# A change to a kernel

A Trainium2 kernel in Tile. Each change is traced through the code before it is run; then its result is given, and at the end why.

## The inputs

From the reference program:

~~~python
D_MODEL = 1024
BATCH = 1
SEQ = 512
DEPTH = 1
CHUNK = 64
Q_BLOCK = 128
MEM_LEN = 256
HEAD_DIM = 64
BR_W = 512
N_BRANCH = 4
A_HEADS = BR_W // (2 * HEAD_DIM)
F_HEADS = BR_W // HEAD_DIM
CONV_W = BR_W
CONV_K = 31
SC_W = BR_W
SC_K = 3
IN_COLS = 3 * BR_W + (3 * BR_W + F_HEADS) + 2 * CONV_W + 3 * SC_W
X_HEADS = 4
X_HEAD_DIM = 128
X_W = X_HEADS * X_HEAD_DIM
D_FF = 2816
FFN_K = 3
EPS = 1e-6
kernel_name = "hybrid_parallel_gated_streaming_encoder"
_drawn_inputs = setup_inputs
def setup_inputs(seed: int = 0) -> dict:
    key = jax.random.key(seed)
    ks = iter(jax.random.split(key, 48))
    L, D = DEPTH, D_MODEL
    def nrm(shape, scale):
        return jax.random.normal(next(ks), shape, jnp.float32) * scale
    def gain(shape):
        return 1.0 + nrm(shape, 0.05)
    return {
        "x": nrm((BATCH, SEQ, D), 1.0),
        "mem": nrm((BATCH, MEM_LEN, D), 1.0),
        "norm_mix_pre": gain((L, D)),
        "norm_mix_post": gain((L, D)),
        "w_in": nrm((L, D, IN_COLS), D ** -0.5),
        "b_fgt": 2.0 + nrm((L, F_HEADS), 0.1),
        "lam_q1": nrm((L, HEAD_DIM), 0.1),
        "lam_k1": nrm((L, HEAD_DIM), 0.1),
        "lam_q2": nrm((L, HEAD_DIM), 0.1),
        "lam_k2": nrm((L, HEAD_DIM), 0.1),
        "diff_norm": gain((L, 2 * HEAD_DIM)),
        "b_glu": nrm((L, 2 * CONV_W), 0.02),
        "conv_dw": nrm((L, CONV_K, CONV_W), CONV_K ** -0.5),
        "conv_dw_b": nrm((L, CONV_W), 0.02),
        "conv_ln_g": gain((L, CONV_W)),
        "conv_ln_b": nrm((L, CONV_W), 0.02),
        "sc_w": nrm((L, SC_K, SC_W), SC_K ** -0.5),
        "w_branch": nrm((L, N_BRANCH, BR_W, D), BR_W ** -0.5),
        "w_gate": nrm((L, D, N_BRANCH * D), D ** -0.5),
        "b_gate": nrm((L, N_BRANCH * D), 0.02),
        "w_out": nrm((L, D, D), D ** -0.5),
        "norm_x_pre": gain((L, D)),
        "norm_x_post": gain((L, D)),
        "norm_mem": gain((L, D)),
        "w_xq": nrm((L, D, X_W), D ** -0.5),
        "w_xkv": nrm((L, D, 2 * X_W), D ** -0.5),
        "w_xo": nrm((L, X_W, D), X_W ** -0.5),
        "norm_ffn_pre": gain((L, D)),
        "norm_ffn_post": gain((L, D)),
        "w_up": nrm((L, D, 2 * D_FF), D ** -0.5),
        "ffn_dw": nrm((L, FFN_K, 2 * D_FF), FFN_K ** -0.5),
        "ffn_dw_b": nrm((L, 2 * D_FF), 0.02),
        "w_down": nrm((L, D_FF, D), D_FF ** -0.5),
    }
def setup_inputs(seed=0):
    import zlib
    import numpy as np
    out = dict(_drawn_inputs(seed))
    spreads = {}
    factors = {'b_fgt': 40.664,
     'lam_q1': 200.0,
     'lam_k2': 200.0,
     'b_glu': 7.569,
     'conv_dw_b': 4.499,
     'conv_ln_g': 2.99,
     'conv_ln_b': 8.0,
     'b_gate': 8.0,
     'ffn_dw_b': 4.171,
     'diff_norm': 3.879,
     'lam_k1': 8.0}
    for name, (base, spread) in spreads.items():
        noise = np.random.default_rng([zlib.crc32(name.encode()), seed]).standard_normal(out[name].shape)
        drawn = base * np.exp(spread * noise) if base else spread * noise
        out[name] = __import__('jax').numpy.asarray(drawn.astype(out[name].dtype))
    for name, factor in factors.items():
        out[name] = (out[name] * factor).astype(out[name].dtype)
    return out
~~~

## The kernel

This version passes the check below. Parts that the changes do not touch are left out, as marked.

~~~python
import math
from collections import deque
from contextlib import ExitStack
from types import SimpleNamespace
import concourse.bass as bass
import concourse.tile as tile
from concourse import mybir
from concourse._compat import with_exitstack
F32 = mybir.dt.float32
F32R = mybir.dt.float32r
AF = mybir.ActivationFunctionType
ALU = mybir.AluOpType
AX = mybir.AxisListType
PSUM = bass.MemoryType.PSUM
DRAM = bass.MemoryType.DRAM
P = 128
S = 512
D = 1024
NT = S // P
NK = D // P
BR = 512
HD = 64
MEM = 256
DFF = 2816
NF = DFF // P
EPS = 1e-6
# ... lines 27 to 32 stand in the diff
O_AQ, O_AK, O_AV, O_FQ, O_FK, O_FV, O_FG = 0, 512, 1024, 1536, 2048, 2560, 3072
O_CA, O_CG, O_SX, O_SB, O_SC = 3080, 3592, 4104, 4616, 5128
class Background:
    def __init__(self, rate, width):
        self.queue, self.rate, self.width = [], rate, width
        self.clock = self.last = self.credit = 0.0
    def add(self, gen, name):
        self.queue.append([name, gen, 0.0])
    def step(self, task):
        try:
            cost, wait = next(task[1])
        except StopIteration:
            self.queue.remove(task)
            return 0.0
        task[2] = self.clock + wait
        return cost
    def tick(self):
        self.credit = min(self.credit + (self.clock - self.last) * self.rate, 4.0)
        self.last = self.clock
        for task in list(self.queue[:self.width]):
            while self.credit > 0 and task in self.queue and task[2] <= self.clock:
                self.credit -= self.step(task)
    def drain(self, name, done=lambda: False):
        while not done() and any(t[0] == name for t in self.queue):
            for task in [t for t in self.queue if t[0] == name][:self.width]:
                self.step(task)
@with_exitstack
def hybrid_layer(ctx: ExitStack, tc: tile.TileContext, a: dict, out: bass.AP):
    nc = tc.nc
    V, A, G, PE, SP = nc.vector, nc.scalar, nc.gpsimd, nc.tensor, nc.sync
    gp = ctx.enter_context(tc.tile_pool(name="g", bufs=1))
    psum = ctx.enter_context(tc.tile_pool(name="ps", bufs=4, space=PSUM))
    dram = ctx.enter_context(tc.tile_pool(name="dr", bufs=1, space=DRAM))
    turn_of = SimpleNamespace(n=0, shared=True)
# ... lines 67 to 76 left out
    w_up, w_down = a["w_up"][0], a["w_down"][0]
    ident = gp.tile([P, P], F32, name="ident")
    G.memset(ident, 0.0)
    G.affine_select(out=ident, in_=ident, pattern=[[-1, P]], compare_op=ALU.not_equal, fill=1.0,
                    base=0, channel_multiplier=1)
    nhalf = gp.tile([P, 8], F32, name="nhalf")
    G.memset(nhalf[:, :4], -0.5)
    G.memset(nhalf[:, 4:], EPS)
# ... lines 85 to 104 left out
    def weights_tile(kind):
        i = w_used[kind]
        w_used[kind] += 1
        return w_tiles.pop((kind, i), None) or gp.tile([P, WB], F32R, tag=f"{kind}{i % 4}", name=kind)
    def split(ps, hi, lo, scale=None):
        if scale is None:
            A.copy(hi, ps)
            V.tensor_tensor(lo, ps, hi.bitcast(F32), ALU.subtract)
        else:
            A.activation(hi, ps, AF.Copy if isinstance(scale, float) else AF.Identity, scale=scale)
            V.scalar_tensor_tensor(lo, ps, scale, hi.bitcast(F32), ALU.mult, ALU.subtract)
    def same(ins):
        return ins
    def load_raw(src, shape, order=same, more=False):
        n = int(math.prod(shape[1:]))
        if more:
# ... lines 121 to 123 left out
            raw = ns.xr.pop(0)
            ns.xr.append(raw)
# ... lines 126 to 128 left out
        order(SP.dma_start(t.rearrange("p (k c) -> p k c", k=shape[1]) if len(shape) == 3 else t, src))
        return raw, shape
    def split_weights(raw, shape, low=V, order=same, shift=0):
# ... lines 132 to 139 left out
        low.tensor_tensor(lo, raw[:, :n], hi.bitcast(F32), ALU.subtract)
# ... lines 141 to 146 left out
    def run_blocks(jobs, ahead=3):
        jobs = iter(jobs)
        pending = []
        def fetch():
            while True:
                job = next(jobs, None)
                if job is None:
                    return
                if job[1] is None:
                    pending.append((job[0]() if callable(job[0]) else job[0] or (), job[2]))
                else:
                    pending.append((load_weights(*job[:2], *job[3:]), job[2]))
                if job[0] is not None:
                    return
        for _ in range(ahead):
            fetch()
        while pending:
            if pending[0][0]:
                fetch()
            w, body = pending.pop(0)
# ... lines 167 to 185 left out
    def by_pass(ps, w, act, sl):
        hi, lo = w
        nk = hi.shape[1]
        for h in range(2):
            ks = range(h * nk // 2, (h + 1) * nk // 2)
            for i, (w_p, x_p) in enumerate(((hi, act[0]), (lo, act[0]), (hi, act[1]))):
                for k in ks:
                    matmul(ps[:, sl], w_p[:, k, :], x_p[:, k, sl], i == k == 0, i == 2 and k == nk - 1)
    def rstd_of(pool, parts, n=1, late=False):
        m = pool.tile([P, n], F32, tag="st_m", name="st_m", bufs=4)
        r = pool.tile([P, n], F32, tag="st_r", name="st_r", bufs=4)
        G.tensor_tensor(m, parts[0], eps[:, :n], ALU.add)
        for i, part in enumerate(parts[1:], 2):
            (V if late and i == len(parts) else G).tensor_tensor(m, m, part, ALU.add)
        G.tensor_tensor(r, m, nhalf[:, :n], ALU.pow)
        return r
    def normed(pool, x_t, gain, y_t, ends=None):
        ms = pool.tile([P, 1], F32, tag="st_s", name="st_s", bufs=4)
        A.activation(y_t, x_t, AF.Square, scale=1.0 / math.sqrt(D), accum_out=ms)
        r = rstd_of(pool, [ms])
        n = D // len(gain)
        for i, g in enumerate(gain):
            end = V.scalar_tensor_tensor(y_t[:, i * n:(i + 1) * n], x_t[:, i * n:(i + 1) * n], r, g, ALU.mult, ALU.mult)
        if ends is not None:
            ends.append(end.ins)
# ... lines 211 to 221 left out
    def new_ht():
        if ht_tiles:
            return ht_tiles.pop(0), ht_tiles.pop(0)
# ... lines 225 to 242 left out
    gain_src = m2bp.tile([1, D], F32, tag="y8b", name="gain_src", bufs=2)
    keep(A.dma_start(gain_src, a["norm_mix_pre"]))
    gain_row = m1p.tile([P, D], F32, tag="pth", name="gain_row", bufs=2)
    keep(G.memset(gain_row[:, 512:], 0.0))
# ... lines 247 to 253 left out
    xs = m1p.tile([P, NT, D], F32, tag="v", name="xs")
    space(m1p, "gap11", LINE - 64)
    for t in range(2):
        keep(SP.dma_start(xs[:, t], x_d[t * P:(t + 1) * P, :]))
    raw_a = [e4() for _ in range(2)]
    mask_a = gp.tile([P, S], F32, name="mask_a")
    G.memset(mask_a, 0.0)
    G.memset(mask_a[0:HD, S - HD:S], BIG)
    for i in range(2):
        keep(SP.dma_start(blocks4(raw_a[i]), first_cols(O_CA, 4 * i)[0]))
    raw_g = [load_raw(*first_cols(O_CG, 4 * i), keep) for i in range(2)]
    for t in range(2, NT):
        keep(SP.dma_start(xs[:, t], x_d[t * P:(t + 1) * P, :]))
# ... lines 267 to 280 left out
    for i, plan in enumerate(plans):
        r_t = m1p.tile([P, P], F32, tag="fbias" if i == 2 else "ck", name=f"rows{i}", bufs=2)
        n = 0
        for name, src, cnt in plan:
            tc.keep_in_program_order(SP.dma_start(r_t[n:n + cnt, :], src))
            where[name] = (i, n)
            n += cnt
        rows.append((r_t, n))
    gain = [bank("sc"), bank("sc")]
    glu = [bank("mm") for _ in range(2)]
    def busy(n):
        keep(PE.matmul(glu[0][:, :n], ones, rest[:, 0, :n], start=True, stop=True))
    for _ in range(3):
# ... lines 294 to 297 left out
    for t in range(2):
        y_t = m1p.tile([P, D], F32, tag="ptl", name="nt", bufs=2)
        parts = [m1p.tile([P, 1], F32, tag=f"st_s{i}", name=f"st_s{i}", bufs=2) for i in range(2)]
        keep(A.activation(y_t[:, :512], xs[:, t, :512], AF.Square, scale=1.0 / math.sqrt(D), accum_out=parts[0]))
        keep(V.tensor_tensor_reduce(y_t[:, 512:], xs[:, t, 512:], xs[:, t, 512:], scale=1.0 / D, scalar=0.0,
                                    op0=ALU.mult, op1=ALU.add, accum_out=parts[1]))
        y01.append(y_t)
        m = m1p.tile([P, 1], F32, tag="st_m", name="st_m", bufs=4)
        r01.append(m1p.tile([P, 1], F32, tag="st_r", name="st_r", bufs=4))
        keep(V.scalar_tensor_tensor(m, parts[1], EPS, parts[0], ALU.add, ALU.add))
        keep(G.tensor_tensor(r01[t], m, nhalf[:, :1], ALU.pow))
    for _ in range(3):
        busy(256)
    wa = [m1p.tile([P, 6 * S], F32R, tag="qk", name="wa", bufs=2)[:, HALF_SHIFT:HALF_SHIFT + 4 * S].rearrange(
        "p (a b) -> p a b", a=4) for _ in range(2)]
# ... lines 313 to 316 left out
    def low_a(i, h):
        keep(G.tensor_tensor(wa[i][:, 2 + h], raw_a[i][:, h], wa[i][:, h].bitcast(F32), ALU.subtract))
# ... lines 319 to 330 left out
    def low(t, half):
        keep(V.tensor_tensor(place(t, half, 1), turned[t, half].rearrange("p (k c) -> p k c", k=4),
                             place(t, half, 0).bitcast(F32), ALU.subtract))
# ... lines 334 to 369 left out
    casts = []
    w_g = [split_weights(*raw, V, lambda ins: casts.append(keep(ins)), HALF_SHIFT) for raw in raw_g]
    glu.extend(bank("av") for _ in range(2))
    for i in range(2):
        for p in range(3):
            first_half(i, p, w_g[i], glu[2:])
            if p == 2 - 2 * i:
                with tc.issue_after(casts[-1].ins):
                    y_t = normed(m1p, xs[:, 2 + i], gain, m1p.tile([P, D], F32, tag="ptl", name="nt", bufs=2))
                to_channels(y_t, ht, 2 + i)
    def pc(name, j=0, n=1):
        i, base = where[name]
        return par[i][:, base + j:base + j + n]
    def to_columns():
        for i, (r_t, n) in enumerate(rows):
            ps = bank("tr")
            transpose(ps[:, :n], r_t[:n, :], n)
            t = gp.tile([P, P], F32, name=f"par{i}")
            V.tensor_copy(t[:, :n], ps[:, :n])
            par.append(t)
    def scaled(name, n, factor):
        t = small[f"s_{name}"]
        V.tensor_scalar(t, pc(name, 0, n), factor, None, ALU.mult)
        return t
    half = {}
    def finish_init():
        to_columns()
        half["glu"] = scaled("b_glu", 8, 0.5)
        half["gate"] = scaled("b_gate", 32, 0.5)
        half["ln_g"] = scaled("ln_g", 4, 0.5)
        half["ln_b"] = scaled("ln_b", 4, 0.5)
        half["dn"] = scaled("dn", 1, 1.0 - LAMBDA_INIT)
    lam, bfg = small["lam"], small["bfg"]
    class Sums:
# ... lines 404 to 423 stand in the diff
            return {(0, 0): (self.w[rows[0], :S], t2), (0, 1): (t1, t3), (1, 0): (self.w[rows[1], :],),
                    (1, 1): (n4,)}[phase, job]
    def load_parts(raw, parts):
        c = 0
        for x in parts:
            SP.dma_start(raw[:, c:c + x.shape[1]], x)
            c += x.shape[1]
    def activation_sums(x, z, eng):
        eng.tensor_tensor(x[:, 2], x[:, 1], z[:, 1], ALU.add)
        eng.tensor_tensor(x[:, 3], x[:, 0], x[:, 1], ALU.subtract)
        eng.tensor_tensor(x[:, 1], x[:, 2], x[:, 0], ALU.subtract)
        eng.tensor_tensor(z[:, 2], z[:, 0], x[:, 1], ALU.subtract)
    SEVEN = {(0, 0): (("M1", 0), ("M6", 1)), (0, 1): (("M5", 2), ("M7", 3)),
             (1, 0): (("M2", 0), ("M3", 2)), (1, 1): (("M4", 1),)}
    def seven_banks(phase):
        names = (("M2", "sc"), ("M3", "tr"), ("M4", "mm")) if phase else (("M1", "sc"), ("M6", "tr"), ("M5", "mm"),
                                                                         ("M7", "av"))
        return {name: [bank(tag) for _ in range(2)] for name, tag in names}
    def y8(dtype=F32R):
        return m2p.tile([P, 4, S], dtype, tag="y8", name="y8", bufs=2)
    def y8b(dtype=F32R):
        return m2bp.tile([P, 4, S], dtype, tag="y8b", name="y8b", bufs=2)
    acc = [m2p.tile([P, S], F32, tag=f"acc{m}", name=f"acc{m}") for m in range(NK)]
    y = {}
    def taps(dst, src, w, n):
        for k in range(n - 1):
            s = n - 1 - k
            ins = V.scalar_tensor_tensor(dst[:, s:], src[:, :S - s], w(k), dst[:, s:], ALU.mult, ALU.add)
        return ins
    conv_u, conv_y = y8(F32), y8(F32)
    def c_jobs():
        st = {}
        def done(j, part, ps):
            if part == 0:
# ... lines 458 to 460 left out
            e = st.pop(j)
# ... lines 462 to 485 left out
    def lam_task():
        keep(G.dma_start(bfg, a["b_fgt"][0].partition_broadcast(P)))
        e = e4()
        vec = e[:, 0, :6 * HD].rearrange("p (i c) -> p i c", i=6)
        for i in range(2):
            G.dma_start(vec[:, i, :], a[f"lam_q{i + 1}"][0].partition_broadcast(P))
            G.dma_start(vec[:, 2 + i, :], a[f"lam_k{i + 1}"][0].partition_broadcast(P))
# ... lines 493 to 496 left out
        V.tensor_tensor(lam, prods[:, 0:1], prods[:, 1:2], ALU.subtract)
# ... lines 498 to 501 left out
    def conv_task(j):
# ... lines 503 to 507 left out
        for k in range(n - 1):
# ... lines 509 to 511 left out
            if k == n - 2:
                conv_ends.append(ins.ins)
# ... lines 514 to 516 left out
    def turn(dst, src, n, between, name, blocks_first=False):
        t = dram.tile([P, n * P], F32, name=name)
# ... lines 519 to 523 left out
        G.dma_start(t, between)
        yield 0.0, 4.0
        form = t.rearrange("(i r) (b x) -> b r i x", r=32, b=4)
        for b in range(4):
            G.dma_start(dst[b * 32:b * 32 + 32].rearrange("r (i x) -> r i x", i=4), form[b])
        yield 0.0, 5.0
    def conv_norm_task():
        xn = m1p.tile([P, 6, S], F32, tag="qk", name="xn", bufs=2)
        tok, chan = (dram.tile([P, NT * S], F32, name=n) for n in ("conv_tok", "conv_chan"))
        yield 0.0, 2.0
        while len(conv_ends) < 4:
# ... lines 535 to 539 left out
        G.dma_start(tok, conv_u.rearrange("p j c -> p (j c)"))
        yield 0.0, 4.0
        form = tok.rearrange("(a r) (b x) -> b r a x", r=32, b=4)
        for b in range(4):
            G.dma_start(xn[b * 32:b * 32 + 32, :4], form[b])
# ... lines 545 to 547 left out
        for t in range(NT):
# ... lines 549 to 553 left out
            V.tensor_scalar(tokens[:, t], tokens[:, t], mv[:, 0:1], r, ALU.subtract, ALU.mult)
# ... lines 555 to 558 left out
        G.dma_start(chan, conv_y.rearrange("p j c -> p (j c)"))
        yield 0.0, 4.0
        while "d" in y:
# ... lines 562 to 564 left out
        for a_ in range(4):
            G.dma_start(xn[a_ * 32:a_ * 32 + 32], form[a_])
# ... lines 567 to 569 left out
        y["c"] = (y8(), y8())
        for j in range(4):
            after = ((O_AQ, 0), (O_AK, 0), (O_AQ, 1), (O_AK, 1))[j]
            while after not in qk_ends:
# ... lines 574 to 607 left out
    def v_jobs(c0, dst):
        st = {}
        for kb in range(4):
            def body(hi, lo, kb=kb):
                if kb == 0:
                    st["ps"] = [bank() for _ in range(NT)]
                if kb == 3:
                    v = m1p.tile([P, 2, NT, BR], F32R, tag="v", name="v")
                    dst.append((v[:, 0], v[:, 1]))
# ... lines 617 to 625 left out
    def qk_jobs(cq, ck, j, then, tag=None):
        st = {}
        rows = (slice(0, HD), slice(HD, P))
        def body_q(hi, lo):
            qk = st["qk"] = m1p.tile([P, 6, S], F32R, tag="qk", name="qk", bufs=2)
            for c, r in enumerate(rows):
                G.memset(qk[rows[1 - c], 4 + c].bitcast(F32), 0.0)
            ps = bank(tag)
            channel_major(ps, (hi, lo), ht)
            for c, r in enumerate(rows):
                copy = A.copy(qk[r, c], ps[r])
                low = V.tensor_tensor(qk[rows[1 - c], c], ps[r], qk[r, c].bitcast(F32), ALU.subtract)
            qk_ends[cq, j] = copy.ins, low.ins
        def body_k(hi, lo):
# ... lines 640 to 642 left out
            for c, r in enumerate(rows):
                A.copy(qk[r, 2 + c], ps[r])
                copy = A.copy(qk[rows[1 - c], 2 + c], ps[r])
                low = V.tensor_tensor(qk[r, 4 + c], ps[r], qk[r, 2 + c].bitcast(F32), ALU.subtract)
            qk_ends[ck, j] = copy.ins, low.ins
            then(qk)
# ... lines 649 to 660 left out
    def values(ps, terms, pt, half):
        n = 2 * half + 2
        for kt in range(n):
            q0 = P if kt == n - 1 else 0
            passes = terms(kt)
            for i, (v, p) in enumerate(passes):
# ... lines 667 to 674 left out
    def a_task(h, qk, v):
        es, pt, av = {}, None, None
        for step in range(6):
# ... lines 678 to 683 left out
            if 1 <= step <= 4:
                if step in (1, 3):
                    pt = pt_tiles()
                to_keys_major(es.pop(step - 1)[:, 0], step, pt[0], pt[1], (step - 1) % 2)
                cost += 0.1 + 0.15 * step
            if step < 4:
# ... lines 690 to 706 left out
                V.scalar_tensor_tensor(e[:, 0, :w], e[:, 0, :w], st[:, 6:7], e[:, 1, :w], ALU.mult,
                                       ALU.subtract)
# ... lines 709 to 716 left out
        yield from turn(x, o, NT, sq, f"head_tok{h}")
# ... lines 718 to 727 left out
        yield from turn(o, x, NT, sq, f"head_chan{h}", True)
        heads_at[h] = "turned"
        while h == 3 and (O_FK, 1) not in qk_ends:
# ... lines 731 to 740 left out
    crows = dram.tile([8, S], F32, name="crows")
    cq = small["cq"].rearrange("p (t h) -> p t h", t=NT)
    def vf_jobs(dst):
        ps, held = {}, []
        groups = ((0, 256), (256, 520))
        def products(kb, tokens):
            hi, lo = held[kb]
            for t in tokens:
                sl = slice(t * P, (t + 1) * P)
                for k in range(2):
                    kk = kb * 2 + k
                    for g, (c0, c1) in enumerate(groups):
                        mm3(ps[t, g][:, :c1 - c0], ht[0][:, kk, sl], ht[1][:, kk, sl], hi[:, k, c0:c1],
                            lo[:, k, c0:c1], kk == 0, kk == NK - 1)
        def done(t):
            for g in range(2):
                hs = slice(4 * g, 4 * g + 4)
                split(ps[t, g][:, :256].rearrange("p (h c) -> p h c", h=4), dst[0][:, t, hs, 0], dst[0][:, t, hs, 1])
            V.tensor_copy(dst[1][:, t], ps[t, 1][:, 256:264])
        for kb in range(4):
            def body(hi, lo, kb=kb):
                held.append((hi, lo))
                if kb == 0:
                    ps.update({(t, g): bank(("mm", "sc")[g]) for t in range(2) for g in range(2)})
                if kb == 3:
                    bg.drain("a3", lambda: heads_at[3] == "values")
                products(kb, (0, 1))
                if kb < 3:
                    return
                dst.append(m1p.tile([P, NT, 8, 2, HD], F32R, tag="v", name="v"))
                dst.append(small["fz_raw"].rearrange("p (t h) -> p t h", t=NT))
                done(0)
                done(1)
                bg.tick()
                for t in range(2, 4):
                    ps.update({(t, g): bank((("av", "tr"), ("mm", "sc"))[t - 2][g]) for g in range(2)})
                    for b in range(4):
                        products(b, (t,))
                        if b % 2:
                            bg.tick()
                    done(t)
                forget_gates(dst[1])
            yield *cols(w_in, O_FV, BR + 8, kb * 2, 2), body
    def forget_gates(z_raw):
# ... lines 785 to 793 left out
        V.tensor_tensor(z, z, d, ALU.subtract)
        V.tensor_scalar(d, u, -1.0, None, ALU.add)
        V.tensor_tensor(d, e, d, ALU.subtract)
        V.reciprocal(u, u)
        V.tensor_tensor(d, d, u, ALU.mult)
        V.tensor_tensor(z, z, d, ALU.subtract)
        row = e4()
        rz = e4()
        G.memset(rz[:8, 1], 1.0)
# ... lines 803 to 807 left out
        G.dma_start(crows, row[:8, 0])
# ... lines 809 to 813 left out
    def f_task(p, qk, v):
        f_steps[p] = 0
        while f_steps[p - 1] < 4:
            yield 0.0, 0.5
        ck = []
        for j in range(2):
            t = m1p.tile([P, S], F32, tag="ck", name="ck", bufs=2)
            G.dma_start(t, crows[2 * p + j:2 * p + j + 1, :].rearrange("a s -> (a s)").partition_broadcast(P))
            ck.append(t)
        yield 0.0, 2.0
        while p == 0 and ((O_FK, 1) not in qk_ends or heads_at[3] != "done"):
            yield 0.0, 0.5
        es, pts, av = {}, None, None
        for step in range(6):
# ... lines 828 to 833 left out
            while step == 1 and f_steps[p - 1] < 6:
# ... lines 835 to 837 left out
            if 1 <= step <= 4:
                if step in (1, 3):
                    pts = [pt_tiles() for _ in range(2)]
                e = es.pop(step - 1)
# ... lines 842 to 844 left out
            if step < 4:
# ... lines 846 to 848 left out
                for j in range(2):
                    head = 2 * p + j
                    bias = m1p.tile([P, S], F32, tag="fbias", name="fbias", bufs=2)
                    G.tensor_scalar(bias[:, :w], ck[j][:, :w], -1.0, cq[:, qt, head:head + 1],
                                    ALU.mult, ALU.add)
                    G.affine_select(out=bias[:, w - P:w], in_=bias[:, w - P:w], pattern=[[-1, P]],
# ... lines 855 to 870 left out
        if "f" not in y:
            y["f"] = (y8(), y8())
        e = e4()
        for j in range(2):
            A.copy(e[0:HD, j], av[j][HD:P])
            V.tensor_tensor(e[j * HD:(j + 1) * HD, 0], av[j][0:HD], e[0:HD, j], ALU.add)
        split(e[:, 0], y["f"][0][:, p], y["f"][1][:, p])
        yield 1.8, 0.0
    first_branch = 3
    def gate_blocks(n, key, dst=lambda m: acc[m], last=None):
        for m0 in range(0, NK, 2):
            st = {}
            def body_g(hi, lo, m, st=st):
                ps = bank()
                channel_major(ps, (hi, lo), ht)
                e = m2p.tile([P, S], F32, tag="ge", name="ge", bufs=2)
                A.activation(e, ps, AF.Tanh, bias=half["gate"][:, n * 8 + m:n * 8 + m + 1], scale=0.5)
                st[m] = e
            def body_b(hi, lo, m0=m0, st=st):
                for i in range(2):
                    m = m0 + i
                    ps = bank()
                    channel_major(ps, (hi[:, :, i * P:(i + 1) * P], lo[:, :, i * P:(i + 1) * P]), y[key])
                    e = st[m]
                    if n == first_branch:
                        V.scalar_tensor_tensor(acc[m], e, 1.0, ps, ALU.add, ALU.mult)
                    else:
                        V.scalar_tensor_tensor(e, e, 1.0, ps, ALU.add, ALU.mult)
                        V.tensor_tensor(dst(m), acc[m], e, ALU.add)
                    if last is not None:
                        last(m)
            for i in range(2):
                yield *cols(w_gate, n * D + (m0 + i) * P), lambda hi, lo, m=m0 + i, f=body_g: f(hi, lo, m)
            yield *cols(w_branch[n], m0 * P, 2 * P, 0, 4), body_b
    va, vf = [], []
    ns = SimpleNamespace()
    def then(f):
# ... lines 908 to 913 stand in the diff
        yield from d_jobs()
        yield then(lambda: bg.add(conv_norm_task(), "conv"))
        wide = m1p.tile([P, NT, D], F32, tag="v", name="wide")
        free = iter([wide[:, i] for i in (0, 1, 2, 3) * 2])
        ns.out_sums = out_sums = Sums(w_out, NK // 2, lambda: next(free), SP, "out_sums")
        steps = {5: (out_sums.load, 0), 6: (out_sums.load, 1), 9: (out_sums.add, 0), 10: (out_sums.store, 0),
                 11: (out_sums.add, 1)}
        for i, job in enumerate(gate_blocks(3, "d")):
            yield job
            if i in steps:
                yield then(lambda f=steps[i]: f[0](f[1]))
        yield then(lambda: y.pop("d"))
        vj = v_jobs(O_AV, va)
        yield then(lambda: (out_sums.store(1), out_sums.load(2), out_sums.load(3)) and None)
        for f, q in ((out_sums.add, 2), (out_sums.add, 3)):
            yield next(vj)
            yield then(lambda f=f, q=q: f(q))
            yield then(lambda q=q: out_sums.store(q))
        yield from vj
        gc = gate_blocks(2, "c")
        for h, n in enumerate((0, 2, 4, 6)):
            yield from qk_jobs(O_AQ, O_AK, h, lambda qk, h=h: bg.add(a_task(h, qk, va), "a3" if h == 3 else "a"))
            if n == 0:
                yield share(False)
            if n:
                yield then(lambda: bg.drain("conv"))
            for _ in range(n):
# ... lines 941 to 955 stand in the diff
            tc.swap_default_side()
        pool = tc.tile_pool(name=name, bufs=1, reuse_waits="tile")
        handle = pool.__enter__()
        if right:
            tc.swap_default_side()
        return pool, handle
    def close(pool):
        pool.__exit__(None, None, None)
    def stage(tag, name):
        return ns.xm.tile([P, D], F32, tag=tag, name=name)
    def open_last_branch():
        close(m1)
        close(m2b)
        ns.xm_, ns.xm = new_pool("xm", True)
        ns.mt = (ns.xm.tile([P, NK, MEM], F32R, tag="mth", name="mth"),
                 ns.xm.tile([P, NK, MEM], F32R, tag="mtl", name="mtl"))
        ns.kx = (ns.xm.tile([P, 4, MEM], F32R, name="kxh"), ns.xm.tile([P, 4, MEM], F32R, name="kxl"))
        ns.gain = stage("s0", "g_mem")
        G.dma_start(ns.gain, a["norm_mem"][0].partition_broadcast(P))
        bg.add(mem_task(), "mem")
        ns.mix_, ns.mixp = new_pool("mix", True)
        ns.mix, ns.mix_parts, ns.wide = {}, {}, None
        qa = [mix_tile("qa0", 4)]
        hl = [[mix_tile(f"m{i}{q}", 4, F32R) for i in range(2)] for q in range(NK // 2)]
        qa.append(mix_tile("qa1", 4))
        ns.mix_a, ns.mix_b, ns.mix_hl = qa, mix_tile("qb", 12), hl
    def mix_tile(tag, n, dtype=F32):
        return ns.mixp.tile([P, n, S // 2], dtype, tag=tag, name="mix")
    def mix_place(m):
        if m % 2 == 0:
            q = m // 2
            ns.mix[q] = (ns.mix_a.pop(0) if ns.mix_a else mix_tile(f"qa{q % 2}", 4)), ns.mix_b[:, 3 * q:3 * q + 3]
        return ns.mix[m // 2][m % 2][:, 0:2].rearrange("p a b -> p (a b)")
    def mix_done(m):
# ... lines 990 to 997 left out
        ns.mix_parts[phase, q] = hi, lo
    def mem_task():
        for t in range(2):
            m_t = stage("s1", "m_t")
            G.dma_start(m_t, mem_d[t * P:(t + 1) * P, :])
# ... lines 1003 to 1006 left out
            yield from turn(y_t, y_t, NK, m_t, f"mem_chan{t}")
# ... lines 1008 to 1019 left out
    def vx_jobs():
        st = {}
        for kb in range(4):
            def body(hi, lo, kb=kb):
                if kb == 0:
                    st["ps"] = [bank() for _ in range(2)]
# ... lines 1026 to 1037 left out
    def last_branch_jobs():
        yield then(open_last_branch)
        gf = gate_blocks(1, "f", mix_place, mix_done)
        yield next(gf)
        yield next(gf)
        yield share(True)
        yield from gf
    def half_norm(ps, gain, dst, i):
# ... lines 1046 to 1048 left out
        A.activation(junk, ps, AF.Square, scale=1.0 / math.sqrt(D), accum_out=ms)
        V.tensor_tensor(dst[:, sl], ps, gain[:, sl], ALU.mult)
        return ms
    def norm_task(t, ms, scaled, src, gain, act):
# ... lines 1053 to 1058 left out
        else:
            SP.dma_start(ns.kept[t * P:(t + 1) * P, :], ns.out[t])
        y_t = normed(ns.work, ns.out[t], [gain], ns.work.tile([P, D], F32, tag="nt", name="nt", bufs=2), ns.normed)
# ... lines 1062 to 1069 left out
    def load_x(t):
        if t < NT:
            ns.x[t] = ns.work.tile([P, D], F32, tag="xin", name="xin", bufs=2)
            G.dma_start(ns.x[t], x_d[t * P:(t + 1) * P, :])
    def open_mix_out():
        close(m2)
        ns.res_, resp = new_pool("res", False)
        ns.xr, ns.normed = None, []
        ns.res = resp
        ns.out = [resp.tile([P, D], F32, name=f"res{t}") for t in range(NT)]
        ns.work_, ns.work = new_pool("work", False)
        ns.mix_u = ns.work.tile([P, 2, S], F32, tag="mix_u", name="mix_u")
        ns.wide = gp.tile([P, NK // 2, D], F32, tag="hth", name="wide")
        ns.post, ns.pre = stage("s0", "g_post"), stage("s1", "g_pre")
        G.dma_start(ns.post, a["norm_mix_post"][0].partition_broadcast(P))
        G.dma_start(ns.pre, a["norm_x_pre"][0].partition_broadcast(P))
        ns.x = {}
        load_x(0)
        load_x(1)
    def mix_out_jobs():
# ... lines 1090 to 1093 left out
        raws, banks, held, ms = [], {}, [], {}
        cuts = [slice(i * S, (i + 1) * S) for i in range(2)]
        def load(n):
            while len(raws) < min(n, len(jobs)):
                phase, q, job = jobs[len(raws)]
                if ns.wide is None:
                    raw = gp.tile([P, WB], F32, tag="wr", name="wr", bufs=2)[:, :D]
                else:
                    raw = ns.wide[:, len(raws) % 4]
                parts = ns.out_sums.parts(phase, job, q)
                load_parts(raw, parts + ns.out_sums.parts(phase, job, q + 1) if len(parts) == 1 and job else parts)
                raws.append(raw)
        def weights(n):
            phase, q, job = jobs[n]
            load(n + 1 if ns.wide is None else n + 3)
            hi, lo = weights_tile("wh")[:, :D], weights_tile("wl")[:, :D]
            split(raws[n], hi, lo)
            return [(hi[:, c], lo[:, c]) for c in cuts],
        def products(n, ws, name=None, tokens=range(2)):
            phase, q, job = jobs[n]
            todo = [(m, a, q, w) for (m, a), w in zip(SEVEN[phase, job], ws)]
            if (phase, job) == (1, 1):
                todo = [(m, a, q + i, w) for m, a, *_ in todo for i, w in enumerate(ws)]
# ... lines 1117 to 1124 left out
        def square(t, i, x):
            ms[t, i] = ns.work.tile([P, 1], F32, tag=f"pm{i}", name=f"pm{i}", bufs=4)
            junk = ns.work.tile([P, 512], F32, tag="junk", name="junk", bufs=2)
            A.activation(junk, x, AF.Square, scale=1.0 / math.sqrt(D), accum_out=ms[t, i])
# ... lines 1129 to 1145 left out
        def ends():
            for name, t, token, i in (("M2", 0, 0, 0), ("M3", 0, 0, 1), ("M2", 1, 1, 0), ("M3", 1, 1, 1),
                                      ("M4", 0, 2, 0), ("M4", 1, 3, 0)):
                for n, ws in held:
# ... lines 1150 to 1159 left out
        def body(n, ws):
# ... lines 1161 to 1163 left out
            if n >= len(jobs) - 3:
                held.append((n, ws))
# ... lines 1166 to 1178 left out
        ns.xp_, ns.xp = new_pool("xp", True)
        ns.xq = (ns.xp.tile([P, 4, S], F32R, tag="xqh", name="xqh"), ns.xp.tile([P, 4, S], F32R, tag="xql", name="xql"))
        ns.plain = None
        ns.pt = {}
        ns.xp_gap = True
    def cross_task(h, half):
# ... lines 1185 to 1201 left out
        while half == 1 and (h, 0) in ns.pt:
# ... lines 1203 to 1209 left out
        ns.pt[h, half] = pt
# ... lines 1211 to 1213 left out
    def xq_jobs():
        held = []
        for h in range(4):
            def body(hi, lo, h=h):
                held.append((hi, lo))
                def part(h, half):
                    sl = slice(half * 256, (half + 1) * 256)
                    ps = bank()
                    (channel_major if h else by_pass)(ps, held[h], ns.hx, sl)
# ... lines 1223 to 1233 left out
    def cross_values(half):
        bg.drain(f"x{half}")
        for j in range(2):
            ps = bank()
            for i in range(2):
                h = 2 * j + i
                pt = ns.pt.pop((h, half))
# ... lines 1241 to 1248 left out
    def open_cross_out():
        ns.ox = (ns.xm.tile([P, 4, S], F32R, tag="mth", name="oxh"),
                 ns.xm.tile([P, 4, S], F32R, tag="mtl", name="oxl"))
        ns.post, ns.pre = stage("s0", "g_post2"), stage("s1", "g_pre2")
        G.dma_start(ns.post, a["norm_x_post"][0].partition_broadcast(P))
        G.dma_start(ns.pre, a["norm_ffn_pre"][0].partition_broadcast(P))
        ns.hf = new_ht()
        ns.kept = dram.tile([S, D], F32, name="kept")
    def cross_out_jobs():
        held = []
        for b in range(4):
            def body(hi, lo, b=b):
                held.append((hi, lo))
                if b < 3:
                    return
                for t in range(NT):
# ... lines 1265 to 1267 left out
                    ms, o = [], ns.work.tile([P, D], F32, tag="xin", name="o", bufs=2)
                    for half in range(2):
                        ps = bank()
                        for k in range(4):
                            wh, wl = held[half * 2 + k // 2]
                            mm3(ps, ns.ox[0][:, k, sl], ns.ox[1][:, k, sl], wh[:, k % 2], wl[:, k % 2],
                                k == 0, k == 3)
                        ms.append(half_norm(ps, ns.post, o, half))
# ... lines 1276 to 1279 left out
    def open_ffn():
# ... lines 1281 to 1285 left out
        ns.fp_, ns.fp = new_pool("ffn", False)
        ns.work = ns.fp
        ns.quart = [quart(q) for q in range(NF // 2 - 1)]
# ... lines 1289 to 1292 left out
    def ring(dtype=F32, name="dw"):
        return ns.fp.tile([P, D], dtype, tag="dw", name=name, bufs=7)
    def token_terms():
        b11, b12, b21, b22 = (ns.plain[k][:, :, i * S // 2:(i + 1) * S // 2] for k in range(2) for i in range(2))
        ns.terms = t1, t2, t3, t4 = [term_tile(i) for i in range(4)]
        V.tensor_tensor(t1, b12, b11, ALU.subtract)
        V.tensor_tensor(t2, b22, t1, ALU.subtract)
        V.tensor_tensor(t3, b22, b12, ALU.subtract)
        V.tensor_tensor(t4, b21, t2, ALU.subtract)
    def split_terms():
        for i, places in enumerate(((4, 5), (6, 7), (0, 1), (2, None))):
# ... lines 1304 to 1306 left out
    def quart_sums(n, behind):
        if ns.quart_sums is None:
            ns.quart_terms, ns.quart_sums = [], []
        for q in range(len(ns.quart_sums), min(n, NF // 2)):
            x = ns.quart[q]
            if q < 10:
                if q % 2 == 0:
                    ns.quart_terms.append(term_tile((3, 6, 7, 0, 1)[q // 2]))
                two = ns.quart_terms[q // 2][:, q % 2 * 2:q % 2 * 2 + 2]
            else:
                two = ns.fp.tile([P, S], F32, tag="s4", name="two").rearrange("p (a b) -> p a b", a=2)
            with tc.issue_after(behind):
                V.tensor_tensor(two[:, 0], x[:, 1], x[:, 3], ALU.add)
                V.tensor_tensor(two[:, 1], x[:, 0], x[:, 1], ALU.subtract)
            V.tensor_tensor(x[:, 1], two[:, 0], x[:, 0], ALU.subtract)
            ns.quart_sums.append(two.rearrange("p a b -> p (a b)"))
    def quart(q, dtype=F32):
        return ns.fp.tile([P, 4, S // 2], dtype, tag=f"qa{q}", name="qa")
    def up_jobs():
        st, held = {}, []
        seven = SEVEN_AT
        raws = {}
        def first_and_taps(c, j, i, src):
            ch = i * NF + j
            st["first"] = A.activation(c[:, i], src, AF.Identity, bias=pc("fb", ch), scale=pc("fdw2", ch)).ins
            st["taps"] = taps(c[:, i], src, lambda k: pc("fdw01", k * 44 + ch), 3).ins
        def gated(c, j):
            if j == NF - 2:
                ns.quart.append(quart(j // 2))
            A.activation(c[:, 0], c[:, 0], AF.Silu)
            V.tensor_tensor(ns.quart[j // 2][:, j % 2 * 2:j % 2 * 2 + 2].rearrange("p a b -> p (a b)"), c[:, 0],
                            c[:, 1], ALU.mult)
        def done(j, i, ps):
            if i == 0:
                st[j] = ns.fp.tile([P, 2, S], F32, tag="c", name="c", bufs=2)
            first_and_taps(st[j], j, i, ps)
# ... lines 1343 to 1352 stand in the diff
                    yield ns.sums.load, q + 2
        steps = sums()
        ns.quart_sums = None
        def step(n=1):
            for _ in range(n):
                f, q = next(steps, (None, None))
                if f == ns.sums.add:
                    with tc.issue_after(st["taps"]):
                        f(q)
                elif f is not None:
                    f(q)
        def half_sums(ps, w, ks):
            hi, lo = w
            for k in ks:
                mm3(ps, hi[:, k], lo[:, k], ns.hf[0][:, k], ns.hf[1][:, k], k == 0, k == NK - 1)
        def plain(j, i):
            return cols(w_up, i * DFF + j * P)
        def load_pair(j):
            if j in seven:
                raws[j] = [ring(name="wg"), ring(name="wv")]
                for i, raw in enumerate(raws[j]):
                    SP.dma_start(raw.rearrange("p (k c) -> p k c", k=NK), plain(j, i)[0])
        def seven_jobs(j):
            n, tok = j + 1, [slice(i * S // 2, (i + 1) * S // 2) for i in range(2)]
            w, x, kept = {}, {}, {}
            old = lambda k, t: [h[:, 4 * k:4 * k + 4, tok[t]] for h in ns.hf]
            def weights(name, raw):
                hi, lo = split_weights(raw, [P, NK, P], V, same, HALF_SHIFT)
                for i, m in enumerate(name):
                    w[m] = hi[:, 4 * i:4 * i + 4], lo[:, 4 * i:4 * i + 4]
                return ()
            def product(ps, name, b, first=True):
                hi, lo = w[name]
                for k in range(4):
                    for i, (w_p, x_p) in enumerate(((hi, b[0]), (hi, b[1]), (lo, b[0]))):
                        matmul(ps[:, :S // 2], w_p[:, k], x_p[:, k], first and i == k == 0, i == 2 and k == 3,
                               not first)
            def add(dst, ps):
                V.tensor_tensor(dst, dst, ps[:, :S // 2], ALU.add)
            def first_weights():
                g, v = raws[j]
                su, s4 = kept["su"], kept["s4"] = ring(name="su"), ns.fp.tile([P, S], F32, tag="s4", name="s4")
# ... lines 1395 to 1397 left out
                V.tensor_tensor(su[:, S:], su[:, :S], g[:, :S], ALU.subtract)
                V.tensor_tensor(v[:, :S], g[:, :S], v[:, :S], ALU.subtract)
                V.tensor_tensor(s4, g[:, S:], su[:, S:], ALU.subtract)
# ... lines 1401 to 1405 left out
            def third_weights():
                weights(("S3", "A22"), raws.pop(j)[1])
# ... lines 1408 to 1412 left out
            def first(_):
# ... lines 1414 to 1423 left out
            def second(_):
# ... lines 1425 to 1427 left out
            def third(_):
# ... lines 1429 to 1455 left out
        def plain_jobs(j):
            for i in range(2):
                def body(hi, lo, i=i):
# ... lines 1459 to 1475 left out
                    held.append((j, i, ps, (hi, lo)))
                    if (j, i) == (1, 1):
                        open_ffn()
                        for m, n, ps, w in held:
# ... lines 1480 to 1484 left out
        while j < NF:
            yield from (seven_jobs if j in seven else plain_jobs)(j)
            j += 2 if j in seven else 1
        for f, q in steps:
            yield then(lambda f=f, q=q: f(q))
    def down_jobs():
        pairs, hold, half = NF // 2, 4, S
        order = [(phase, q) for phase in range(2) for q in range(pairs)]
        raws, parts, held, banks = [], {}, [], {}
        def load(n):
            while len(raws) < min(n, 2 * len(order)):
                (phase, q), job = order[len(raws) // 2], len(raws) % 2
                raw = ring()
                load_parts(raw, ns.sums.parts(phase, job, q))
                raws.append(raw)
        def split_to(hi, lo, x):
            A.copy(hi, x)
            parts["low"] = V.tensor_tensor(lo, x, hi.bitcast(F32), ALU.subtract).ins
        def load_post():
            ns.post = term_tile(5).rearrange("p a b -> p (a b)")
            G.dma_start(ns.post, a["norm_ffn_post"][0].partition_broadcast(P))
        def reload():
            ns.out = [term_tile(t).rearrange("p a b -> p (a b)") for t in range(NT)]
            for t in range(NT):
                SP.dma_start(ns.out[t], ns.kept[t * P:(t + 1) * P, :])
        def activations(phase, q):
            if (phase, q) == (0, 0):
                hi, lo = (gp.tile([P, WB], F32R, tag="wr", name="wr", bufs=2) for _ in range(2))
            elif (phase, q) == (1, pairs - 1):
                hi, lo = (ns.fp.tile([P, D], F32R, tag=f"qa{i}", name="a3") for i in range(2))
            else:
# ... lines 1516 to 1519 left out
                hi, lo = slot[:, :D], slot[:, D:]
# ... lines 1521 to 1523 left out
            if phase:
                new = ns.fp.tile([P, S], F32, tag="s4l", name="one")[:, :S // 2]
                V.tensor_tensor(new, x[:, 2], x[:, 1], ALU.subtract)
# ... lines 1527 to 1533 left out
        def weights(phase, q, job):
            n = 2 * (phase * pairs + q) + job
            load(n + 3)
# ... lines 1537 to 1539 left out
            if (phase, job) == (1, 1):
                both = ns.fp.tile([P, D], F32R, tag=f"qa{q - 1}", name="n4") if q else ring(F32R, "n4")
# ... lines 1542 to 1544 left out
            if (phase, q) == (1, pairs - 1):
                hi, lo = (ring(F32R, "dwr") for _ in range(2))
            else:
                hi, lo = weights_tile("wh")[:, :D], weights_tile("wl")[:, :D]
# ... lines 1549 to 1558 left out
        def square(x, i, pieces=1):
            n, ms = S // pieces, []
            for c in range(pieces):
                ms.append(ns.fp.tile([P, 1], F32, tag=f"pm{i}", name=f"pm{i}", bufs=4))
                A.activation(ns.fp.tile([P, S], F32, tag="s4h", name="junk")[:, :n], x[:, c * n:(c + 1) * n], AF.Square,
                             scale=1.0 / math.sqrt(D), accum_out=ms[c])
# ... lines 1565 to 1567 left out
        def middle(job):
            if job == 0:
                m1 = gp.tile([P, WB], F32, tag="wr", name="wr", bufs=2)
                parts["m1"] = m1[:, :D].rearrange("p (t c) -> p t c", t=2)
# ... lines 1572 to 1595 left out
        def finish(t, halves, r):
            for i in halves:
                o = halves[i]
                n = S // 2 if (t, i) == (1, 1) else S
                for c in range(0, S, n):
                    d = slice(i * S + c, i * S + c + n)
                    V.scalar_tensor_tensor(o[:, c:c + n], o[:, c:c + n], r, ns.out[t][:, d], ALU.mult, ALU.add)
                    (A if n < S and c else SP).dma_start(out[t * P:(t + 1) * P, d], o[:, c:c + n])
                yield
        def ends():
            m1, u, z7, z = (parts[n] for n in ("m1", "u", "z7", "z"))
            waiting = None
            def whole(name, t, x, pieces=1):
                for c in range(pieces):
                    cut = slice(c * S // pieces, (c + 1) * S // pieces)
                    ps = bank("av") if c else None
                    for q, job, ws in held:
# ... lines 1613 to 1617 left out
                    else:
                        V.tensor_tensor(x, x, banks[name][t], ALU.add)
                        if pieces == 2:
                            next(waiting)
                return x
            spare = [ring(name="o") for _ in range(2)]
            spare.append(gp.tile([P, WB], F32, tag="wr", name="wr", bufs=2)[:, :D])
            with tc.manual_schedule(engines={e.engine for e in (PE, V, A, G)}):
# ... lines 1626 to 1639 left out
        def body(phase, q, job, ws):
# ... lines 1641 to 1648 left out
            if phase and q >= pairs - hold:
                held.append((q, job, ws))
# ... lines 1651 to 1662 left out
    def all_jobs():
        yield from mixer_jobs()
        yield from last_branch_jobs()
        yield then(lambda: bg.drain("mem"))
        yield then(open_mix_out)
        yield from mix_out_jobs()
        yield from kx_jobs()
        yield from vx_jobs()
        yield then(open_cross)
        yield from xq_jobs()
        yield then(open_cross_out)
        yield from cross_out_jobs()
        yield from up_jobs()
        yield from down_jobs()
# ... lines 1677 to 1679 left out
_INS = ['x', 'mem', 'norm_mix_pre', 'norm_mix_post', 'w_in', 'b_fgt', 'lam_q1', 'lam_k1', 'lam_q2', 'lam_k2',
        'diff_norm', 'b_glu', 'conv_dw', 'conv_dw_b', 'conv_ln_g', 'conv_ln_b', 'sc_w', 'w_branch', 'w_gate',
        'b_gate', 'w_out', 'norm_x_pre', 'norm_x_post', 'norm_mem', 'w_xq', 'w_xkv', 'w_xo', 'norm_ffn_pre',
        'norm_ffn_post', 'w_up', 'ffn_dw', 'ffn_dw_b', 'w_down']
def kernel(**inputs):
# ... lines 1685 to 1687 left out
    from concourse import mybir as _mybir
    from concourse.bass_utils import run_bass_kernel_spmd as _run
# ... lines 1690 to 1695 left out
    out = nc.dram_tensor("out_0", (1, S, D), _mybir.dt.float32, kind="ExternalOutput").ap()
# ... lines 1697 to 1700 left out
~~~

## The check

Each version is built for the chip and then run in the instruction-level simulator with its race detector on. The run must end, and the outputs must be finite and agree with the reference within bounds. A version can fail by a data race, a semaphore race, a deadlock, NaN or inf, wrong values, a read of memory that it has not written, or a refusal by the build. The simulator fills memory that was never written with NaN and refuses most reads of bytes that still belong to an earlier tile. Tile gives a tile its slot at its first write; tiles of one tag take their slots in the order in which the code first writes them, while other ready work may be reordered; a deadlock over slots is found when the kernel is built.

## Change 1, to the kernel above

~~~diff
--- before.py
+++ after.py
@@ -27,6 +27,7 @@
 WB = 2 * 520
 LINE = 256
 HALF_SHIFT = 16
+EARLY = 2
 SEVEN_AT = (4, 6, 8, 10, 12, 14, 16, 19)
 BIG = -float(2.0 ** 100)
 LAMBDA_INIT = 0.8 - 0.6 * math.exp(-0.3 * 0)
@@ -404,20 +405,23 @@
         def __init__(self, w, pairs, tile, queue, name):
             self.w, self.tile, self.queue, self.held = w, tile, queue, {}
             self.pairs, self.dram = pairs, dram.tile([pairs * P, 2 * D], F32, name=name)
-        def load(self, q):
+        def load(self, q, halves=(0, 1)):
             if q < self.pairs:
-                self.held[q] = [self.tile() for _ in range(2)]
-                for i, x in enumerate(self.held[q]):
+                for i in halves:
+                    x = self.tile()
+                    self.held.setdefault(q, []).append(x)
                     self.queue.dma_start(x, self.w[(2 * q + i) * P:(2 * q + i + 1) * P, :])
-        def add(self, q):
+        def add(self, q, halves=(0, 1)):
             (b11, b12), (b21, b22) = ((x[:, :S], x[:, S:]) for x in self.held[q])
-            V.tensor_tensor(b22, b22, b12, ALU.subtract)
-            V.tensor_tensor(b12, b12, b11, ALU.subtract)
-            V.tensor_tensor(b11, b22, b11, ALU.add)
-            V.tensor_tensor(b21, b21, b11, ALU.subtract)
-        def store(self, q):
-            for i, x in enumerate(self.held.pop(q)):
-                self.queue.dma_start(self.dram[q * P:(q + 1) * P, i * D:(i + 1) * D], x)
+            if 0 in halves:
+                V.tensor_tensor(b22, b22, b12, ALU.subtract)
+                V.tensor_tensor(b12, b12, b11, ALU.subtract)
+            if 1 in halves:
+                V.tensor_tensor(b11, b22, b11, ALU.add)
+                V.tensor_tensor(b21, b21, b11, ALU.subtract)
+        def store(self, q, halves=(0, 1)):
+            for i in halves:
+                self.queue.dma_start(self.dram[q * P:(q + 1) * P, i * D:(i + 1) * D], self.held[q][i])
         def parts(self, phase, job, q):
             rows = [slice((2 * q + i) * P, (2 * q + i + 1) * P) for i in range(2)]
             t2, t1, n4, t3 = (self.dram[q * P:(q + 1) * P, i * S:(i + 1) * S] for i in range(4))
@@ -908,6 +912,16 @@
         return None, None, f
     def kv_blocks(p):
         return qk_jobs(O_FQ, O_FK, p, lambda qk: bg.add(f_task(p, qk, vf), "f"), None if p else "av")
+    def down_early():
+        own = y8(F32).rearrange("p a b -> p (a b)")
+        tiles = iter([own[:, i * D:(i + 1) * D] for i in range(2)] * EARLY)
+        f = ns.sums = Sums(w_down, NF // 2, lambda: next(tiles), SP, "sums")
+        for q in range(EARLY):
+            for g, halves in ((f.load, (0,)), (f.load, (1,)), (None, ()), (f.add, (0,)), (f.add, (1,)), (f.store, (0,)),
+                              (f.store, (1,)), (None, ())):
+                yield then(lambda g=g, q=q, halves=halves: g and g(q, halves) and None)
+        while True:
+            yield then(lambda: None)
     def mixer_jobs():
         yield from c_jobs()
         yield then(lambda: bg.add(lam_task(), "lam"))
@@ -941,15 +955,23 @@
                 yield next(gc)
         yield then(lambda: bg.drain("a"))
         yield then(lambda: bg.drain("a3", lambda: heads_at.get(3) in (3, "values")))
-        yield from vf_jobs(vf)
+        early = down_early()
+        for job in vf_jobs(vf):
+            yield job
+            yield next(early)
         yield then(lambda: bg.drain("a3", lambda: heads_at[3] == "turned"))
-        yield from kv_blocks(0)
+        for job in kv_blocks(0):
+            yield job
+            yield next(early)
         ga = gate_blocks(0, "a")
         for p in range(1, 4):
-            yield from kv_blocks(p)
+            for job in kv_blocks(p):
+                yield job
+                yield next(early)
             yield then(lambda: bg.drain("a3"))
             for _ in range(4):
                 yield next(ga)
+                yield next(early)
         yield then(lambda: bg.drain("f"))
     def new_pool(name, right):
         if right:
@@ -1343,10 +1365,10 @@
             if i == 1:
                 gated(st[j], j)
         def sums():
-            ns.sums = Sums(w_down, NF // 2, lambda: ring(name="wp"), G, "sums")
-            yield ns.sums.load, 0
-            yield ns.sums.load, 1
-            for q in range(NF // 2):
+            ns.sums.tile, ns.sums.queue = lambda: ring(name="wp"), G
+            yield ns.sums.load, EARLY
+            yield ns.sums.load, EARLY + 1
+            for q in range(EARLY, NF // 2):
                 yield ns.sums.add, q
                 yield ns.sums.store, q
                 if q + 2 < NF // 2:
~~~

### Trace

1. The diff, in order.
 - A constant `EARLY = 2` is added.
 - `Sums.load`, `add` and `store` gain `halves=(0, 1)`. `held` is filled by `setdefault(...).append`, and `store` no longer pops.
 - `down_early` is new. It takes one `y8(F32)` tile (tag `y8`, `bufs=2`), creates `ns.sums` with its DRAM tile on queue `SP`, yields 16 working steps, then yields empty ones for ever.
 - `mixer_jobs` places one such step after each job of `vf_jobs`, of `kv_blocks(p)` and of the four `ga` jobs.
 - `sums()` in `up_jobs` no longer builds `Sums`. It switches `tile` and `queue`, and covers q from 2.

2. `Sums` with default arguments, as `out_sums` uses it. `load(0)` runs i = 0 and 1; each takes `next(free)` and issues its DMA, so the tile sequence is the old one. `add` runs the same four subtract/add lines in the same order. `store` sends `self.held[q][i]` to `i * D`. Does the missing pop keep a tile alive? A tile's release depends on its accessors in the traced program, and each q is loaded once, so no list grows to three entries. The printed `parts` lines read only `self.dram` and `self.w`.

3. The split form for q = 0. `load(0,(0,))` takes `own[:, 0:1024]` and `load(0,(1,))` takes `own[:, 1024:2048]`. The list now has two entries, so the unpack in `add` works. `add(0,(0,))` gives b22-b12, then b12-b11, while b11 is still raw. `add(0,(1,))` gives b11 = b22+b11, then b21-b11. `store(0,(0,))` writes [b11|b12], both final by then, and `store(0,(1,))` writes [b21|b22]. The values equal those of the undivided code. The iterator has 2 × 2 = 4 entries, and 2 q × 2 loads use exactly 4, so no `StopIteration` arises.

4. q = 1 reuses the halves of `own`. Can `load(1,(0,))` overwrite bytes that `store(0,(0,))` is still sending? The Trainium skill's DMA page says that placing two DMAs on the same queue is not a substitute for waiting on the completion semaphore. Both go through one Tile tile, so the write-after-read is tracked and a wait is emitted. The four additions are also tracked against the loads and stores.

5. Shapes and operands. `y8(F32)` is [128, 4, 512]; flattened it is 2048 wide, or two 1024-wide halves. `w_down` rows (2q+i)·128 onward are [128, 1024]. The V operands are fp32 in SBUF and all start at partition 0, so the two-input quadrant hazard does not apply. No pool grows, because `y8` keeps two slots.

6. Generator mechanics. `then(f)` gives `(None, None, f)`; `fetch` appends `((), f)` and reads on until a job with a source. The lambda binds `g`, `q` and `halves` as defaults, and `g and ... and None` is None for every step, since the methods return None. The trailing `while True` covers any number of later `next(early)` calls. `ns` is defined before it. `ns.sums` is set at the first `next(early)`, long before `up_jobs`.

7. The `y8` slots. Written in order: `conv_u`, `conv_y`, the pair `y["c"]`, `own`, then the pair `y["f"]`. The `tile()` call may happen at fetch time, ahead of the bodies, but the slot is taken at the first write. The first DMA into `own` is issued after the first `vf` body. Is `y["c"]` still needed then? `gate_blocks(2, "c")` yields 4 × 3 = 12 jobs, and n = 0, 2, 4, 6 consumes 12, all before `vf_jobs`. So `own` waits only for matmuls already traced. The lines that place `y["a"]` and `y["d"]` are left out. `c` and `f` fill both `y8` slots in their own turns, while `a` overlaps each of them.

8. `y["f"]` needs both slots, so its second tile must wait for `own`. Where is the last access of `own`? Steps: 4 in `vf`, 2 in `kv_blocks(0)` (two bodies are visible), 2 in `kv_blocks(1)`, 4 in `ga`, 2 in `kv_blocks(2)`; step 15, `store(1,(1,))`, falls after the first `ga` job of p = 2. Where is `f_task(0)`? It waits while `heads_at[3] != "done"`, and the a-task of head 3 waits for `(O_FK, 1)` in `qk_ends`, so its six steps start only after `kv_blocks(1)`. It could end during p = 1's `ga`, before step 15 in code order.

9. Would that order deadlock? `split` writes f-hi into the slot freed by `y["c"]`, and f-lo waits for the release of `own`. The remaining accesses of `own` are a load from `w_down`, four V operations and two stores. None reads f-lo, `e`, or a PSUM bank held by `f_task`. The f-lo write carries no `keep` or `issue_after`, so ready work on V and SP may pass it. `own` is first written before f-hi and f-lo, so the tag order holds too. The blocked write holds its `e4` tile and f-hi, and `own` depends on neither. No cycle forms, only a stall.

10. SP now carries waiting stores between weight loads. A store waits for V, which waits for an earlier SP load; all those predecessors are traced earlier and need none of the later weights. The stall costs time only.

11. `sums()` in `up_jobs`. It loads 2 and 3. For q = 2 it adds, stores and loads 4; for q = 8 it loads 10; q = 9 and 10 load nothing. All q from 0 to 10 are therefore stored once, 0 and 1 early. `self.tile` is an instance attribute, so the new lambda is used, and G issues the DMAs. `f == ns.sums.add` compares bound methods of the same object. At most two q's are in the `dw` ring, as before, and the series ends six steps sooner.

12. Readers in `down_jobs`. `load_parts` reads rows q = 0 and 1 of the DRAM tile through SP. They were written by SP much earlier, and the DRAM tile is tracked. The DRAM pool is opened in the outer context and lives on.

13. Weighing. Arithmetic, coverage of q, and iterator counts agree. The riskiest new access is `own` in the `y8` ring, overlapping f-lo's claim. It is closed by `gc` having consumed all 12 jobs before, and by `own`'s remaining work, the `load`/`add`/`store` of q = 1, not depending on `f_task`. What remains is a slot deadlock at build time from unseen `y8` users or ordering edges. The forecast is that the version passes.

Verdict before the run: it passes the check (chance of passing: 79 in 100).

### Result

The version passed the check.

## Why change 1 passed

A near version produced NaN or inf:

~~~text
NonfiniteError: sums_2921 has 65536 nan elements, 100%
~~~

From that version to this one:

~~~diff
--- before.py
+++ after.py
@@ -972,4 +972,5 @@
             for _ in range(4):
                 yield next(ga)
+                yield next(early)
         yield then(lambda: bg.drain("f"))
     def new_pool(name, right):
~~~

The easiest break is `down_early` being pulled too few times. `up_jobs` sums only `range(EARLY, NF // 2)`, so q = 0 and 1 depend on it. Each q takes eight pulls, and `store(1, (1,))` is the fifteenth. `vf_jobs` gives four. Each `kv_blocks(p)` gives two, counted from its two visible bodies (the `yield` lines are left out). Together that is 4 + 4 × 2 = 12. The `yield next(early)` after `yield next(ga)` adds 3 × 4, making 24, so the fifteenth pull comes after the first `ga` job of p = 2.

The near version lacks that line. It stops at pull 12, `add(1, (0,))`. The second `add` and both stores of q = 1 never happen, and 128 rows of `sums` stay unwritten.

The first `parts` read of those rows is likely `t2`, [128, 512], or 65536 elements. That matches "sums_2921 has 65536 nan elements, 100%". The simulator's NaN fill of unwritten memory makes it visible. The rule comes from the code: a generator runs only as far as it is pulled.

On a chip. No chip run of this version is shown, and a pass in the simulator leaves that open.

The trace in hindsight. The forecast was right. Step 8 decides it: its counts of 4, 2, 2, 4 and 2 put `store(1,(1,))` after the first `ga` job of p = 2, and step 11 uses this for "0 and 1 early". The recount agrees. Step 13, however, names the `y8` overlap as riskiest and never tests what happens with fewer pulls.

Step 1 is false: "yields 16 working steps"; there are 16 yields, but four carry `None`, so 12 do work.

Step 7 rested on left-out lines for `y["a"]` and `y["d"]`, and step 8 on two visible bodies for the job count. The pass settles the doubt about a slot deadlock at build time.

To carry over. When work is moved into a generator advanced by other loops, count the pulls on every path against the last yield that stores data, and check that a later loop which skips those items starts where the stores really ended.
